# A change to a kernel

A Trainium2 kernel in Tile. Each change is traced through the code before it is run; then its result is given, and at the end why.

## The inputs

From the reference program:

~~~python
D_MODEL = 2048
BATCH = 1
SEQ = 256
DEPTH = 1
HEAD_DIM_A = 64
HQ_A = 16
HKV_A = 4
GQA_GROUP = HQ_A // HKV_A
WINDOW = 128
ROPE_THETA = 10000.0
H_B = 4
DK_B = D_MODEL // 2 // H_B
DV_B = D_MODEL // H_B
GK_RANK = 16
GK_NORMALIZER = 16.0
CHUNK = 64
D_FF = ((8 * D_MODEL // 3 + 255) // 256) * 256
CONV_WIDTH = 3
EPS = 1e-6
Q_A = HQ_A * HEAD_DIM_A
KV_A = HKV_A * HEAD_DIM_A
QK_B = H_B * DK_B
V_B = H_B * DV_B
SPLIT_SIZES = (Q_A, KV_A, KV_A, QK_B, QK_B, V_B, GK_RANK, V_B, D_MODEL, D_MODEL)
IN_COLS = sum(SPLIT_SIZES)
kernel_name = "hybrid_swa_gla_convffn_block"
_drawn_inputs = setup_inputs
def setup_inputs(seed: int = 0) -> dict:
    key = jax.random.key(seed)
    ks = jax.random.split(key, 24)
    def nrm(k, shape, scale):
        return jax.random.normal(k, shape, jnp.float32) * scale
    L, D = DEPTH, D_MODEL
    return {
        "x": nrm(ks[0], (BATCH, SEQ, D), 1.0),
        "c": nrm(ks[1], (BATCH, D), 1.0),
        "positions": jnp.broadcast_to(jnp.arange(SEQ, dtype=jnp.int32), (BATCH, SEQ)),
        "w_mod": nrm(ks[2], (L, D, 6 * D), 0.5 * D ** -0.5),
        "b_mod": nrm(ks[3], (L, 6 * D), 0.02),
        "mix_norm_pre": 1.0 + nrm(ks[4], (L, D), 0.02),
        "mix_norm_post": 1.0 + nrm(ks[5], (L, D), 0.02),
        "w_in": nrm(ks[6], (L, D, IN_COLS), D ** -0.5),
        "attn_sinks": nrm(ks[7], (L, HQ_A), 0.5),
        "w_gk_up": nrm(ks[8], (L, GK_RANK, QK_B), GK_RANK ** -0.5),
        "b_gk": nrm(ks[9], (L, QK_B), 0.1),
        "gla_norm": 1.0 + nrm(ks[10], (L, DV_B), 0.02),
        "w_branch_attn": nrm(ks[11], (L, Q_A, D), Q_A ** -0.5),
        "w_branch_gla": nrm(ks[12], (L, V_B, D), V_B ** -0.5),
        "w_out": nrm(ks[13], (L, D, D), D ** -0.5),
        "ffn_norm_pre": 1.0 + nrm(ks[14], (L, D), 0.02),
        "ffn_norm_post": 1.0 + nrm(ks[15], (L, D), 0.02),
        "w_up": nrm(ks[16], (L, D, 2 * D_FF), D ** -0.5),
        "conv_w": nrm(ks[17], (L, CONV_WIDTH, 2 * D_FF), CONV_WIDTH ** -0.5),
        "conv_b": nrm(ks[18], (L, 2 * D_FF), 0.02),
        "w_down": nrm(ks[19], (L, D_FF, D), D_FF ** -0.5),
    }
def setup_inputs(seed=0):
    import zlib
    import numpy as np
    out = dict(_drawn_inputs(seed))
    spreads = {}
    factors = {'mix_norm_pre': 5.344,
     'mix_norm_post': 8.0,
     'attn_sinks': 200.0,
     'b_gk': 4.575,
     'gla_norm': 8.0,
     'ffn_norm_pre': 20.514,
     'ffn_norm_post': 93.373,
     'conv_b': 22.205}
    for name, (base, spread) in spreads.items():
        noise = np.random.default_rng([zlib.crc32(name.encode()), seed]).standard_normal(out[name].shape)
        drawn = base * np.exp(spread * noise) if base else spread * noise
        out[name] = jnp.asarray(drawn.astype(out[name].dtype))
    for name, factor in factors.items():
        out[name] = (out[name] * factor).astype(out[name].dtype)
    return out
~~~

## The kernel

This version passes the check below. Parts that the changes do not touch are left out, as marked.

~~~python
from contextlib import ExitStack
import numpy as np
import concourse.bass as bass
import concourse.tile as tile
from concourse import mybir
from concourse._compat import with_exitstack
F32 = mybir.dt.float32
F32R = mybir.dt.float32r
I32 = mybir.dt.int32
AF = mybir.ActivationFunctionType
ALU = mybir.AluOpType
AX = mybir.AxisListType
ET = mybir.EngineType
P = 128
D = 2048
KC = D // P
TOK = 256
EPS = 1e-6
NFF = 44
NG = 22
HW = 1024
C_ID, C_INV, C_MASK, C_SCAN = 0, 128, 160, 416
C_END = 672
V_BMOD, V_PRE1, V_POST1, V_PRE2, V_POST2, V_BGK, V_SINK = 0, 96, 112, 128, 144, 160, 168
V_END = 184
W_GN, W_CW, W_CB = 0, 512, 512 + 264
W_END = 512 + 352
@with_exitstack
def block_kernel(ctx: ExitStack, tc: tile.TileContext, x, cvec, pos, idn, cst, vec, vec2, gmask,
# ... lines 30 to 32 left out
    const = ctx.enter_context(tc.tile_pool(name="const", bufs=1))
    big = ctx.enter_context(tc.tile_pool(name="big", bufs=1))
    rawp = ctx.enter_context(tc.tile_pool(name="rawp", bufs=6))
    hip = ctx.enter_context(tc.tile_pool(name="hip", bufs=3))
    lop = ctx.enter_context(tc.tile_pool(name="lop", bufs=3))
    tmp = ctx.enter_context(tc.tile_pool(name="tmp", bufs=6))
    sgp = ctx.enter_context(tc.tile_pool(name="sgp", bufs=3))
    vbp = ctx.enter_context(tc.tile_pool(name="vbp", bufs=2))
    sm = ctx.enter_context(tc.tile_pool(name="sm", bufs=4))
    psp = ctx.enter_context(tc.tile_pool(name="psp", bufs=1, space=bass.MemoryType.PSUM))
    def bank(i):
        return psp.tile([P, 512], F32, name=f"ps{i}", tag=f"b{i}")
    def region(tag, shape, name, dt=F32):
        return big.tile(shape, dt, name=name, tag=tag)
    def t2k():
        return tmp.tile([P, 512], F32, name="t2k", tag="t2k")
    def small(n, tag):
        return sm.tile([P, n], F32, name=tag, tag=tag)
    S = {}
    ident = const.tile([P, P], F32, name="ident")
    nc.sync.dma_start(out=ident, in_=idn)
    ccol = const.tile([P, KC], F32, name="ccol")
# ... lines 55 to 59 left out
    vc = const.tile([P, V_END], F32, name="vc")
    nc.sync.dma_start(out=vc, in_=vec)
    posi = const.tile([P, 2], I32, name="posi")
    cs = const.tile([P, C_END - P], F32, name="cs")
    vc2 = const.tile([P, W_END], F32, name="vc2")
    gm = const.tile([P, P], I32, name="gm")
    sqj = const.tile([P, 512], mybir.dt.bfloat16, name="sqj")
    def late_consts():
        nc.sync.dma_start(out=vc2[:, W_CW:], in_=vec2[:, W_CW:])
        nc.sync.dma_start(out=cs, in_=cst[:, P:])
        nc.sync.dma_start(out=gm, in_=gmask)
        nc.sync.dma_start(out=posi, in_=pos)
    def cc(o, n):
        return cs[:, o - P:o - P + n]
    onec = const.tile([P, 1], F32, name="onec")
    nc.gpsimd.memset(onec, 1.0)
    modc = const.tile([P, 96], F32, name="modc")
    acol = const.tile([P, 32], F32, name="acol")
    gcol = const.tile([P, 32], F32, name="gcol")
    mhalf = const.tile([P, 4], F32, name="mhalf")
    nc.gpsimd.memset(mhalf, -0.5)
    hx = region("H", [P, KC, 2, TOK], "h", F32R)
    h_hi, h_lo = hx[:, :, 0], hx[:, :, 1]
    def rstd_of(ss, n, denom):
        ms = small(n, f"ms{n}")
        nc.vector.tensor_scalar(out=ms, in0=ss, scalar1=1.0 / denom, scalar2=EPS, op0=ALU.mult, op1=ALU.add)
        rs = small(n, f"rs{n}")
        nc.gpsimd.tensor_tensor(rs, ms, mhalf[:, :n], op=ALU.pow)
        return rs
    def diag_of(rs):
        dg = sgp.tile([P, P], F32, name="diag", tag="diag", bufs=2)
        nc.vector.tensor_scalar(out=dg, in0=ident, scalar1=rs, scalar2=None, op0=ALU.mult)
        return dg
# ... lines 93 to 100 left out
        def c_diag(n):
            dg = t2k()
            for j in range(4):
                nc.vector.tensor_scalar(out=dg[:, j * P:(j + 1) * P], in0=ident, scalar1=ccol[:, 4 * n + j:4 * n + j + 1],
                                        scalar2=None, op0=ALU.mult)
            ps = bank(n)
            nc.tensor.matmul(out=ps, lhsT=ones[:, :P], rhs=dg, start=True, stop=True)
            return ps
        def c_copy(n, ps):
            nc.scalar.copy(cact[:, n * 512:(n + 1) * 512], ps)
        def sums(t):
            ssx = small(2, "ssx")
            nc.vector.scalar_tensor_tensor(out=junk[:, t, :HW], in0=xh[:, t, :HW], scalar=1.0, in1=xh[:, t, :HW],
                                           op0=ALU.mult, op1=ALU.mult, accum_out=ssx[:, 0:1])
            nc.scalar.activation(junk[:, t, HW:], xh[:, t, HW:], AF.Square, accum_out=ssx[:, 1:2])
            return ssx
        def scale(ssx):
            ssy = small(1, "ssy")
            nc.vector.tensor_tensor(ssy, ssx[:, 0:1], ssx[:, 1:2], op=ALU.add)
            return diag_of(rstd_of(ssy, 1, float(D)))
# ... lines 121 to 139 left out
    items = []
    def mod_item(idx, post=None):
        items.append(dict(kind="mod", src=wM[idx], n=D, idx=idx, post=post))
    def bias_item(c):
        items.append(dict(kind="bias", src=wS[c], n=D, c=c))
    def w_item(src, n, mm, side=1, hold=None):
        items.append(dict(kind="w", src=src, n=n, mm=mm, side=side, hold=hold))
    def mod_proc(it, half, raw):
# ... lines 148 to 159 left out
    def bias_proc(it, half, raw):
        c = it["c"]
        sh = modc[:, c:c + 1]
        if c == 0 and half == 0:
            S["E"] = region("E", [P, 2, D], "bias_v")
        acc = S["E"][:, 0, half * HW:(half + 1) * HW]
        if c == 0:
            nc.vector.tensor_scalar(out=acc, in0=raw, scalar1=sh, scalar2=None, op0=ALU.mult)
        else:
            nc.vector.scalar_tensor_tensor(out=acc, in0=raw, scalar=sh, in1=acc, op0=ALU.mult, op1=ALU.add)
        if c == KC - 1 and half:
            side.append(bias_side())
    def load(it, half):
        w = min(it["n"], HW)
        raw = rawp.tile([P, HW], F32, name="raw", tag="raw")
        it["raw", half] = raw[:, :w]
        nc.sync.dma_start(out=raw[:, :w], in_=it["src"][:, half * HW:half * HW + w])
    def prep(it, half):
        raw = it.pop(("raw", half))
# ... lines 179 to 187 left out
        else:
            hi = hip.tile([P, HW], F32R, name="hi", tag="hi")
            lo = lop.tile([P, HW], F32R, name="lo", tag="lo")
# ... lines 191 to 196 left out
    side = []
    at_bufs = []
    def side_step(n=1):
        for _ in range(n):
            while side:
                try:
                    next(side[0])
                    break
                except StopIteration:
                    side.pop(0)
    def mm3(o, lh, ll, rh, rl, start, stop):
        nc.tensor.matmul(out=o, lhsT=lh, rhs=rh, start=start, stop=False)
        nc.tensor.matmul(out=o, lhsT=lh, rhs=rl, start=False, stop=False)
        nc.tensor.matmul(out=o, lhsT=ll, rhs=rh, start=False, stop=stop)
    def split_to(hi_ap, lo_ap, src_ap):
        nc.scalar.copy(hi_ap, src_ap)
        nc.vector.tensor_tensor(lo_ap, src_ap, hi_ap.bitcast(F32), op=ALU.subtract)
    def outer_mm(c, n_all, x_of, evac, split=False, mid=None):
        def one(c, t, n, hi, lo):
            xh_, xl_ = x_of()
            i = 4 * t + n
            if c == 0:
                S["acc", i] = bank(i)
            ns = slice((n % 2) * 512, (n % 2 + 1) * 512)
            ts = slice(t * P, (t + 1) * P)
            mm3(S["acc", i], xh_(c)[:, ts], xl_(c)[:, ts], hi[:, ns], lo[:, ns], c == 0, c == n_all - 1)
            if c == n_all - 1:
                evac(t, n, S["acc", i])
        def go(it, half, hi, lo):
            if not split or c < n_all - 3:
                for n in (2 * half, 2 * half + 1):
                    for t in range(2):
                        one(c, t, n, hi, lo)
                return
            for n in (2 * half, 2 * half + 1):
                one(c, 0, n, hi, lo)
            S["held", c, half] = (hi, lo)
            if c == n_all - 1 and half == 1:
                cs_ = range(n_all - 3, n_all)
                for c_, n in [(c_, n) for c_ in cs_ for n in range(4)] if mid else [(c_, n) for n in range(4) for c_ in cs_]:
                    if n == 2 and c_ == n_all - 1 and mid:
                        mid()
                    one(c_, 1, n, *S["held", c_, n // 2])
        return go
    def half_mm(bi, half, hi, lo, x2, nk):
        if half == 0:
            S["hb"] = bank(bi)
        ps = S["hb"]
        for j in range(8):
            c = half * 8 + j
            fs = slice(j * P, (j + 1) * P)
            a = (ps, hi[:, fs], x2[:, c].rearrange("p s t -> p (s t)"))
            b = (ps[:, :TOK], lo[:, fs], x2[:, c, 0])
            for o, w, m in ((a, b) if c < nk - 1 else (b, a)):
                nc.tensor.matmul(out=o, lhsT=w, rhs=m, start=c == 0 and o is ps, stop=c == nk - 1 and o is ps)
        return ps if (half + 1) * 8 == nk else None
    def halves(o, ps, scale=1.0):
        nc.scalar.activation(o, ps[:, TOK:], AF.Copy, scale=scale)
        nc.vector.scalar_tensor_tensor(out=o, in0=ps[:, :TOK], scalar=scale, in1=o, op0=ALU.mult, op1=ALU.add)
        return o
    def make_h1(c):
        def go():
            a = acol[:, c:c + 1]
            nc.vector.scalar_tensor_tensor(out=a, in0=modc[:, 16 + c:17 + c], scalar=1.0,
                                           in1=vc[:, V_PRE1 + c:V_PRE1 + c + 1], op0=ALU.add, op1=ALU.mult)
            nc.scalar.activation(h_hi[:, c], xnT[:, c], AF.Copy, scale=a)
            nc.vector.scalar_tensor_tensor(out=h_lo[:, c], in0=xnT[:, c], scalar=a, in1=h_hi[:, c].bitcast(F32),
                                           op0=ALU.mult, op1=ALU.subtract)
        return go
    def make_h2(c):
        def go():
            ht = t2k()[:, :TOK]
            nc.scalar.activation(ht, xnT[:, c], AF.Identity, scale=acol[:, c:c + 1], bias=modc[:, c:c + 1])
            split_to(h_hi[:, c], h_lo[:, c], ht)
        return go
    def h_of():
        return lambda c: h_hi[:, c], lambda c: h_lo[:, c]
    def evac_1(t, n, ps):
        if t == 0 and n == 0:
            S["C"] = region("C", [P, 4096], "qkv")
            S["qkv"] = S["C"][:, 0:3072].rearrange("p (t n) -> p t n", t=2)
            S["vb", 3] = vbp.tile([P, 2, 512], F32, name="vb", tag="vb")
        dst = S["vb", 3][:, t] if n == 3 else S["qkv"][:, t, n * 512:(n + 1) * 512]
        if t == 0:
            nc.scalar.copy(dst, ps)
        else:
            nc.vector.tensor_copy(dst, ps)
    for c in range(KC):
        mod_item(16 + c, post=make_h1(c))
        w_item(wS[c], D, outer_mm(c, KC, h_of, evac_1), side=0)
    def evac_2(t, n, ps):
        if t == 0 and n == 0:
            S["gs"] = region("A", [P, 2, D], "gs")
        g = S["gs"][:, t, n * 512:(n + 1) * 512]
        nc.scalar.activation(g, ps, AF.Silu)
        nc.vector.tensor_tensor(g, g, vc2[:, W_GN:W_GN + 512], op=ALU.mult)
    for c in range(KC):
        mod_item(c, post=make_h2(c))
        w_item(wOG[c], D, outer_mm(c, KC, h_of, evac_2), side=0)
        if c == 12:
            items[-1]["start"] = lambda: nc.sync.dma_start(out=vc2[:, :W_CW], in_=vec2[:, :W_CW])
    cos2 = const.tile([P, 2, 64], F32, name="cos2")
    sin2 = const.tile([P, 2, 64], F32, name="sin2")
    def rope_tables():
        posf = small(2, "posf")
        nc.vector.tensor_copy(posf, posi)
        tb = t2k()
        ang, kk, r = (tb[:, i * 64:(i + 1) * 64] for i in range(3))
# ... lines 305 to 307 left out
        MAGIC = 12582912.0
# ... lines 309 to 318 left out
        PI = 3.1415925
# ... lines 320 to 327 left out
        nc.vector.tensor_scalar(out=sin2[:, :, 0:32], in0=sin2[:, :, 32:64], scalar1=-1.0, scalar2=None,
                                op0=ALU.mult)
    def gk_mm(it, half, hi, lo):
        ps = bank(0)
        for c in range(KC):
            nc.tensor.matmul(out=ps[:32], lhsT=hi[:, c * 32:(c + 1) * 32], rhs=hx[:, c].rearrange("p s t -> p (s t)"),
                             start=c == 0, stop=c == KC - 1)
        S["bsc"] = bf1[:, 0]
        halves(S["bsc"][:32, 8], ps[:32])
# ... lines 337 to 369 left out
    def qk_mm(f, n):
        def go(it, half, hi, lo):
            if n == 0 and half == 0:
                S["qkb"] = bf1[:, 1]
            ps = half_mm(1 - n % 2, half, hi, lo, hx, KC)
            if ps is None:
                return
            halves(S["qkb"][:, f], ps, 0.0625 if f < 8 else 1.0)
            if n % 4 == 3:
                side.append(gla_scores(n // 4))
        return go
    bias_q = list(range(KC))
    rest = list(range(32, 48)) + list(range(64, 80)) + list(range(48, 64))
    def extra(k=1):
        for _ in range(k):
            if bias_q:
                bias_item(bias_q.pop(0))
            elif rest:
                mod_item(rest.pop(0))
    w_item(wGK, 256, gk_mm, side=0)
# ... lines 390 to 402 left out
    def make_at():
        for i in range(4):
            if i < 2:
                a = S["C"][:, 3072 + 384 * i:3456 + 384 * i].rearrange("p (a b) -> p a b", a=3)
            else:
                a = const.tile([P, 3, P], F32, name=f"at{i}")
            nc.gpsimd.memset(a, 0.0)
            at_bufs.append(a)
# ... lines 411 to 416 left out
        def v4(a):
            return a.rearrange("p (f n c) -> p f n c", f=2, c=64)
        def v3(a):
            return a.rearrange("p (f t) -> p f t", f=2)
# ... lines 421 to 456 left out
        at = at_bufs[h]
# ... lines 458 to 474 left out
    def gla_out(h):
        at = at_bufs[h]
        vb = S["vb", h]
        gs = S["gs"]
        on = []
        ss = small(2, "ssg")
        pss = []
        for t in range(2):
# ... lines 483 to 486 left out
            else:
                nc.tensor.matmul(out=ps, lhsT=at[:, 1], rhs=vb[:, 0], start=True, stop=False)
                nc.tensor.matmul(out=ps, lhsT=at[:, 2], rhs=vb[:, 1], start=False, stop=True)
            o = t2k()
            nc.scalar.activation(o, ps, AF.Square, accum_out=ss[:, t:t + 1])
            on.append(o)
        rs = rstd_of(ss, 2, 512.0)
        for t in range(2):
            nc.vector.scalar_tensor_tensor(out=on[t], in0=pss[t], scalar=rs[:, t:t + 1],
                                           in1=gs[:, t, h * 512:(h + 1) * 512], op0=ALU.mult, op1=ALU.mult)
        yield
        if "ob" not in S:
            S["ob"] = region("BF", [P, 16, 2, TOK], "ob", F32R)
        ob_hi, ob_lo = S["ob"][:, :, 0], S["ob"][:, :, 1]
        for t in range(2):
            pt = bank(6 + t)
            for j in range(4):
                nc.tensor.transpose(pt[:, j * P:(j + 1) * P], on[t][:, j * P:(j + 1) * P], ident)
            split_to(ob_hi[:, 4 * h:4 * h + 4, t * P:(t + 1) * P], ob_lo[:, 4 * h:4 * h + 4, t * P:(t + 1) * P],
                     pt.rearrange("p (j t) -> p j t", t=P))
        S["outs"] = S.get("outs", 0) + 1
        yield
    def drain_outs():
        while S.get("outs", 0) < 4:
            side_step()
    def blk_mm(bi, u):
        def go(it, half, hi, lo):
            if u == 0 and half == 0:
                S["bacc"] = [bank(2 - 2 * (bi % 2)), bank(3 - 2 * (bi % 2))]
            acc = S["bacc"]
            for t in range(2):
                ts = slice(t * P, (t + 1) * P)
                for kk in range(2):
                    c = u * 4 + half * 2 + kk
                    ns = slice(kk * 512, (kk + 1) * 512)
                    mm3(acc[t], h_hi[:, c, ts], h_lo[:, c, ts], hi[:, ns], lo[:, ns], c == 0, c == KC - 1)
            if u < 3 or half == 0:
                return
            if bi == 0:
                v = vbp.tile([P, 2, 512], F32, name="vb", tag="vb")
            else:
                v = S["E"][:, 1, (bi - 1) * 1024:bi * 1024].rearrange("p (t e) -> p t e", t=2)
            S["vb", bi] = v
            for t in range(2):
                nc.scalar.copy(v[:, t], acc[t])
            side.append(gla_out(bi))
            if bi == 2:
                side.append(attn_side())
        return go
    for bi in range(3):
        for u in range(4):
            w_item(wV[bi, u], D, blk_mm(bi, u))
            if u != 1 or bi == 2:
                extra()
    def bias_side():
        on = t2k()[:, :P]
        nc.gpsimd.memset(on, 1.0)
        onr = sgp.tile([P, P], F32R, name="ones", tag="diag", bufs=2)
        nc.scalar.copy(onr, on)
        for pair in ((3, 0), (1, 2)):
            parts = []
            for n in pair:
                hl = [tmp.tile([P, 512], F32R, name="bias_s", tag="t2k") for _ in range(2)]
                split_to(hl[0], hl[1], S["E"][:, 0, n * 512:(n + 1) * 512])
                parts.append(hl)
            yield
            for n, hl in zip(pair, parts):
                ps = bank(4 + n)
                for i in range(2):
                    nc.tensor.matmul(out=ps, lhsT=onr, rhs=hl[i], start=i == 0, stop=i == 1)
                for t in range(2):
                    dst = S["vb", 3][:, t] if n == 3 else S["qkv"][:, t, n * 512:(n + 1) * 512]
                    nc.vector.tensor_tensor(dst, ps, dst, op=ALU.add)
        yield
        yield from gla_out(3)
    def attn_side():
        qkv = S["qkv"]
        S["E2"] = region("E", [P, 4096], "tT")
        tT = S["E2"][:, 0:2560].rearrange("p (c t) -> p c t", t=TOK)
        oa = region("A", [P, 8, 2, TOK], "oa", F32R)
        oa_hi, oa_lo = oa[:, :, 0], oa[:, :, 1]
        S["oa"] = oa
        amask = cc(C_MASK, 256)
        for t in range(2):
            for n in range(3):
                w = 512 if n < 2 else 256
                nh = w // 64
                rw = qkv[:, t, n * 512:n * 512 + w].rearrange("p (h d) -> p h d", d=64)
                s3 = t2k()[:, :w].rearrange("p (h d) -> p h d", d=64)
                cb = cos2[:, t].unsqueeze(1).to_broadcast([P, nh, 64])
                sa = sin2[:, t, 0:32].unsqueeze(1).to_broadcast([P, nh, 32])
                sb = sin2[:, t, 32:64].unsqueeze(1).to_broadcast([P, nh, 32])
                nc.vector.tensor_tensor(s3[:, :, 0:32], rw[:, :, 32:64], sa, op=ALU.mult)
                nc.vector.tensor_tensor(s3[:, :, 32:64], rw[:, :, 0:32], sb, op=ALU.mult)
                nc.vector.tensor_tensor(rw, rw, cb, op=ALU.mult)
                nc.vector.tensor_tensor(rw, rw, s3, op=ALU.add)
            yield
        yield
        for t in range(2):
            for q, (c0, n) in enumerate(((0, 4), (4, 4), (8, 2))):
                pt = bank((6, 7, 2)[q])
                for j in range(n):
                    nc.tensor.transpose(pt[:, j * P:(j + 1) * P], qkv[:, t, (c0 + j) * P:(c0 + j + 1) * P], ident)
                nc.scalar.copy(tT[:, c0:c0 + n, t * P:(t + 1) * P],
                               pt[:, :n * P].rearrange("p (c t) -> p c t", t=P))
            yield
        def scores(g, t):
            gp, par = g // 2, g % 2
            b0 = 64 * par
            nb = t + 1
            nk = P * nb
            hn = 4 // nb
            sc = [t2k() for _ in range(nb)]
            mx = small(4, "mx")
            sk = vc[:, V_SINK + g * 4:V_SINK + g * 4 + 4]
            for u in range(nb):
                ps = bank(2 + u)
                for j in range(hn):
                    jj = u * hn + j
                    nc.tensor.matmul(out=ps[:, j * nk:(j + 1) * nk],
                                     lhsT=tT[b0:b0 + 64, gp * 4 + jj, t * P:(t + 1) * P],
                                     rhs=tT[b0:b0 + 64, 8 + gp, 0:nk], start=True, stop=True)
                for j in range(hn):
                    jj = u * hn + j
                    nc.vector.tensor_tensor_reduce(sc[u][:, j * nk:(j + 1) * nk], ps[:, j * nk:(j + 1) * nk],
                                                   amask[:, 256 - nk:256], 0.125, sk[:, jj:jj + 1], ALU.add, ALU.max,
                                                   mx[:, jj:jj + 1])
            nm = small(4, "nm")
            es = small(4, "es")
            dn = small(4, "dn")
            nc.vector.tensor_scalar(out=nm, in0=mx, scalar1=-1.0, scalar2=None, op0=ALU.mult)
            nc.vector.tensor_tensor(es, sk, mx, op=ALU.subtract)
            nc.scalar.activation(es, es, AF.Exp)
            for jj in range(4):
                sl = sc[jj // hn][:, (jj % hn) * nk:(jj % hn + 1) * nk]
                nc.scalar.activation(sl, sl, AF.Exp, bias=nm[:, jj:jj + 1], accum_out=dn[:, jj:jj + 1])
            nc.vector.tensor_tensor(dn, dn, es, op=ALU.add)
            nc.vector.reciprocal(dn, dn)
            for jj in range(4):
                sl = sc[jj // hn][:, (jj % hn) * nk:(jj % hn + 1) * nk]
                nc.scalar.activation(sl, sl, AF.Copy, scale=dn[:, jj:jj + 1])
            return sc
        def ptrans(g, t, sc):
            nb = t + 1
            nk = P * nb
            hn = 4 // nb
            res = []
            for kb in range(nb):
                ps = bank(4 + kb)
                for jj in range(4):
                    u, j = jj // hn, jj % hn
                    nc.tensor.transpose(ps[:, jj * P:(jj + 1) * P],
                                        sc[u][:, j * nk + kb * P:j * nk + (kb + 1) * P], ident)
                pT = t2k()
                nc.scalar.copy(pT, ps)
                res.append(pT)
            return res
        def pv(g, t, pT):
            gp, par = g // 2, g % 2
            b0 = 64 * par
            nb = t + 1
            ps = bank(6 + (g * 2 + t) % 2)
            for kb in range(nb):
                nc.tensor.matmul(out=ps[b0:b0 + 64, :], lhsT=qkv[:, kb, 1280 + g * 64:1280 + (g + 1) * 64],
                                 rhs=pT[kb], start=(kb == 0), stop=(kb == nb - 1))
            ha = oa_hi[b0:b0 + 64, gp * 4:(gp + 1) * 4, t * P:(t + 1) * P]
            la = oa_lo[b0:b0 + 64, gp * 4:(gp + 1) * 4, t * P:(t + 1) * P]
            split_to(ha, la, ps[b0:b0 + 64, :].rearrange("p (j t) -> p j t", t=P))
        order = [(g, t) for g in range(4) for t in range(2)]
        sc_q, pt_q = [], []
        for s in range(len(order) + 2):
            if s >= 2:
                pv(*pt_q.pop(0))
            if 1 <= s <= len(order):
                g, t, sc = sc_q.pop(0)
                pt_q.append((g, t, ptrans(g, t, sc)))
            if s < len(order):
                g, t = order[s]
                sc_q.append((g, t, scores(g, t)))
            yield
            yield
    def gate_mm(f, br, bi):
        def go(it, half, hi, lo):
            ps = half_mm(bi, half, hi, lo, hx, KC)
            if ps is None:
                return
            sg = sgp.tile([P, TOK], F32, name="sg", tag="sg")
            nc.scalar.activation(sg, halves(sg, ps), AF.Sigmoid)
            S["sg", br, f] = sg
        return go
    def tb(f):
        if f < 8:
            if ("tb", f // 4) not in S:
                S["tb", f // 4] = vbp.tile([P, 4, TOK], F32, name="tb", tag="vb")
            return S["tb", f // 4][:, f % 4]
        t_, o_ = (S["C"], 3072 + (f - 8) * TOK) if f < 12 else (S["E2"], 2560 + (f - 12) * TOK)
        return t_[:, o_:o_ + TOK]
    def ob_mm(f, bi):
        def go(it, half, hi, lo):
            ps = half_mm(bi, half, hi, lo, S["ob"], KC)
            if ps is None:
                return
            o = halves(tb(f), ps)
            nc.vector.tensor_tensor(o, o, S.pop(("sg", 1, f)), op=ALU.mult)
        return go
    def oa_mm(f, bi):
        def go(it, half, hi, lo):
            ps = half_mm(bi, half, hi, lo, S["oa"], 8)
            if f == 0:
                mg = region("BF", [P, 2, 16, TOK], "mg", F32R)
                S["mgd"] = mg[:, 0], mg[:, 1]
            sg = S.pop(("sg", 0, f))
            sa = halves(sgp.tile([P, TOK], F32, name="sa", tag="sg"), ps)
            nc.vector.tensor_tensor(sg, sa, sg, op=ALU.mult)
            nc.vector.tensor_tensor(sg, sg, tb(f), op=ALU.add)
            split_to(S["mgd"][0][:, f], S["mgd"][1][:, f], sg)
        return go
    seq = [("g", 0), ("g", 1)]
    for f in range(16):
        seq += ([("g", f + 2)] if f < 14 else []) + [("o", f)]
    for u, (kind, f) in enumerate(seq):
        if kind == "g":
            w_item(wGB[f], D, gate_mm(f, 1, u % 2), side=2 if u == 1 else 1)
        else:
            w_item(wBB[f], D, ob_mm(f, u % 2))
            if f == 0:
                items[-1]["start"] = drain_outs
        if u >= 3 and u % 4:
            extra()
    for f in range(16):
        w_item(wGA[f], D, gate_mm(f, 0, (2 * f) % 4))
        if f == 10:
            items[-1]["start"] = lambda: side.append(resid_side())
        w_item(wBA[f], 1024, oa_mm(f, (2 * f + 1) % 4))
        extra()
    def bcast_row(key, cols, banks):
        on = t2k()[:, :P]
        nc.gpsimd.memset(on, 1.0)
        onr = sgp.tile([P, P], F32R, name="ones", tag="diag", bufs=2)
        nc.scalar.copy(onr, on)
        sp = small(32, "sp")
        hc, lc = sp[:, :16].bitcast(F32R), sp[:, 16:].bitcast(F32R)
        split_to(hc, lc, cols)
        for n in range(4):
            if n % 2 == 0:
                S[key, n // 2] = vbp.tile([P, 1024], F32, name="row", tag="vb")
            ps = bank(banks[n % len(banks)])
            dgs = []
            for part in (0, 16):
                dg = tmp.tile([P, 512], F32R, name="dgr", tag="t2k")
                nc.vector.tensor_tensor(dg.rearrange("p (c q) -> p c q", q=P), ident.unsqueeze(1).to_broadcast([P, 4, P]),
                                        sp[:, part + 4 * n:part + 4 * n + 4].unsqueeze(2).to_broadcast([P, 4, P]),
                                        op=ALU.mult)
                dgs.append(dg)
            yield
            for i, dg in enumerate(dgs):
                nc.tensor.matmul(out=ps, lhsT=onr, rhs=dg, start=i == 0, stop=i == 1)
            nc.scalar.copy(S[key, n // 2][:, (n % 2) * 512:(n % 2 + 1) * 512], ps)
    def row(key, n):
        return S[key, n // 2][:, (n % 2) * 512:(n % 2 + 1) * 512]
    def resid_side():
        nc.vector.tensor_tensor(gcol[:, 0:16], modc[:, 32:48], vc[:, V_POST1:V_POST1 + 16], op=ALU.mult)
        yield from bcast_row("g1r", gcol[:, 0:16], (4, 5, 6, 7))
        yield
    def load_x():
        S["xr"] = region("E", [P, 2, D], "xr")
        for t in range(2):
            nc.sync.dma_start(out=S["xr"][:, t], in_=x[t])
    def g2_side():
        nc.vector.tensor_tensor(gcol[:, 16:32], modc[:, 80:96], vc[:, V_POST2:V_POST2 + 16], op=ALU.mult)
        yield from bcast_row("g2r", gcol[:, 16:32], (4, 5, 6, 7))
        yield
    def rstd4(ss):
        jk, ms, rs = small(4, "r4j"), small(1, "r4m"), small(1, "r4r")
        nc.vector.tensor_scalar(out=jk, in0=ss, scalar1=1.0 / D, scalar2=EPS, op0=ALU.mult, op1=ALU.add, accum_out=ms)
        nc.gpsimd.tensor_tensor(rs, ms, mhalf[:, :1], op=ALU.pow)
        return rs
    def evac_out(t, n, ps):
        if n == 0:
            if t == 0:
                S["x1"] = region("A", [P, 2, D], "x1")
            S["ss4"] = small(4, "ss4")
            S["yg"] = []
        nc.scalar.activation(sqj, ps, AF.Square, accum_out=S["ss4"][:, n:n + 1])
        yg = t2k()
        nc.vector.tensor_tensor(yg, ps, row("g1r", n), op=ALU.mult)
        S["yg"].append(yg)
        if n < 3:
            return
        rs = rstd4(S["ss4"])
        if t == 1:
            h2_act(0, 2)
            h2_hi(0, 2)
        x1, xr = S["x1"][:, t], S["xr"][:, t]
        ss = small(4, "ss4")
        for n in range(4):
            ns = slice(n * 512, (n + 1) * 512)
            nc.vector.scalar_tensor_tensor(out=x1[:, ns], in0=S["yg"][n], scalar=rs, in1=xr[:, ns], op0=ALU.mult,
                                           op1=ALU.add)
            nc.scalar.activation(sqj, x1[:, ns], AF.Square, accum_out=ss[:, n:n + 1])
        if t == 1:
            h2_lo_(0, 2)
# ... lines 789 to 796 left out
    def h2_first():
        nc.vector.scalar_tensor_tensor(out=acol[:, 16:32], in0=modc[:, 64:80], scalar=1.0,
                                       in1=vc[:, V_PRE2:V_PRE2 + 16], op0=ALU.add, op1=ALU.mult)
        S["h2x"] = region("H", [P, KC, 2, TOK], "h2", F32R)
        S["h2"] = S["h2x"][:, :, 0], S["h2x"][:, :, 1]
        for n in range(4):
            h2_mm(0, n)
        for n in range(2):
            h2_act(0, n)
            h2_hi(0, n)
            h2_lo_(0, n)
    def h2_second():
        wm = bank(7)
        for _ in range(40):
            nc.tensor.matmul(out=wm[:, :TOK], lhsT=S["mgd"][0][:, 0, :P], rhs=S["mgd"][0][:, 0], start=True, stop=True)
        for n in range(4):
            h2_mm(1, n)
        for n in range(4):
            h2_act(1, n)
            h2_hi(1, n)
            h2_lo_(1, n)
    def h2_mm(t, n):
        pt = bank(4 * t + n)
        S["h2p", t, n] = pt
        for j in range(4):
            c = 4 * n + j
            nc.tensor.matmul(out=pt[:, j * P:(j + 1) * P], lhsT=S["x1"][:, t, c * P:(c + 1) * P], rhs=S["dg", t],
                             start=True, stop=True)
    def h2_act(t, n):
        ht = t2k()
        S["h2t", t, n] = ht
        pt = S["h2p", t, n]
        for j in range(3):
            c = 4 * n + j
            nc.scalar.activation(ht[:, j * P:(j + 1) * P], pt[:, j * P:(j + 1) * P], AF.Identity,
                                 scale=acol[:, 16 + c:17 + c], bias=modc[:, 48 + c:49 + c])
    def h2_hi(t, n):
        ht, pt = S["h2t", t, n], S["h2p", t, n]
        c = 4 * n + 3
        nc.vector.tensor_scalar(out=ht[:, 3 * P:], in0=pt[:, 3 * P:], scalar1=acol[:, 16 + c:17 + c],
                                scalar2=modc[:, 48 + c:49 + c], op0=ALU.mult, op1=ALU.add)
        nc.vector.tensor_copy(S["h2"][0][:, 4 * n:4 * n + 4, t * P:(t + 1) * P],
                              ht.rearrange("p (j t) -> p j t", t=P))
    def h2_lo_(t, n):
        hv = S["h2"][0][:, 4 * n:4 * n + 4, t * P:(t + 1) * P]
        nc.vector.tensor_tensor(S["h2"][1][:, 4 * n:4 * n + 4, t * P:(t + 1) * P],
                                S["h2t", t, n].rearrange("p (j t) -> p j t", t=P), hv.bitcast(F32), op=ALU.subtract)
    def mg_of():
        return lambda c: S["mgd"][0][:, c], lambda c: S["mgd"][1][:, c]
    for c in range(KC):
        w_item(wO[c], D, outer_mm(c, KC, mg_of, evac_out, True, h2_first),
               hold={KC - 3: ("H", True, 0), KC - 2: ("C", True, 0)}.get(c))
        items[-1]["wo"] = c
        if c == 2:
            items[-1]["start"] = load_x
        if c in (0, 1, 2, 4, 5, 6, 8, 10, 12):
            extra()
    assert not rest and not bias_q
    act = {}
    def act_hi(i):
        return act["a"][:, i] if i < 16 else act["c"][:, i - 16]
    def act_lo(i):
        return act["b"][:, i] if i < 16 else act["c"][:, 8 + i - 16]
    def up_mm(i, part, gi):
        def go(it, half, hi, lo):
            if part == 0 and gi == 0 and half == 0:
                ab = region("BF", [P, 2, 16, TOK], "act_ab", F32R)
                act["a"], act["b"] = ab[:, 0], ab[:, 1]
                act["c"] = region("E", [P, 16, TOK], "act_c", F32R)
            ps = half_mm(2 * (gi % 2) + part, half, hi, lo, S["h2x"], KC)
            if ps is None:
                return
            if part == 0:
                S["z"] = t2k()
            z = S["z"][:, part * TOK:(part + 1) * TOK]
            f = part * NFF + i
            w0, w1, w2 = (vc2[:, W_CW + k * 88 + f:W_CW + k * 88 + f + 1] for k in range(3))
            u = halves(sgp.tile([P, TOK], F32, name="u", tag="sg"), ps)
            nc.scalar.activation(z, u, AF.Identity, scale=w2, bias=vc2[:, W_CB + f:W_CB + f + 1])
            nc.vector.scalar_tensor_tensor(out=z[:, 1:], in0=u[:, 0:TOK - 1], scalar=w1, in1=z[:, 1:],
                                           op0=ALU.mult, op1=ALU.add)
            nc.vector.scalar_tensor_tensor(out=z[:, 2:], in0=u[:, 0:TOK - 2], scalar=w0, in1=z[:, 2:],
                                           op0=ALU.mult, op1=ALU.add)
            if part == 0:
                nc.scalar.activation(z, z, AF.Silu)
            else:
                zg = S["z"][:, 0:TOK]
                nc.vector.tensor_tensor(z, z, zg, op=ALU.mult)
                split_to(act_hi(gi), act_lo(gi), z)
        return go
    def evac_y1(t, n, ps):
        if t == 0 and n == 0:
            S["y1"] = region("C", [P, 2, D], "y1")
        dst = S["y1"][:, t, n * 512:(n + 1) * 512]
        if t:
            nc.vector.tensor_copy(dst, ps)
        else:
            nc.scalar.copy(dst, ps)
    def evac_y2(t, n, ps):
# ... lines 896 to 899 left out
        def gate(m):
            yg = t2k()
            (nc.gpsimd if m < 2 + t else nc.vector).tensor_tensor(yg, y1[:, m * 512:(m + 1) * 512], row("g2r", m),
                                                                  op=ALU.mult)
            S["yg"].append(yg)
        ns = slice(n * 512, (n + 1) * 512)
        nc.vector.tensor_tensor(y1[:, ns], ps, y1[:, ns], op=ALU.add)
        nc.scalar.activation(sqj, y1[:, ns], AF.Square, accum_out=S["ss4"][:, n:n + 1])
        gate(n)
        if n < 3:
            return
        rs = rstd4(S["ss4"])
        for n in range(4):
            ns = slice(n * 512, (n + 1) * 512)
            y = y1[:, ns]
            nc.vector.scalar_tensor_tensor(out=y, in0=S["yg"][n], scalar=rs, in1=S["x1"][:, t, ns], op0=ALU.mult,
                                           op1=ALU.add)
            nc.sync.dma_start(out=out[t * P:(t + 1) * P, ns], in_=y)
    g2m = list(range(80, 96))
    for grp in range(2):
        for gi in range(NG):
            i = grp * NG + gi
            w_item(wU[i], D, up_mm(i, 0, gi))
            if grp == 0 and gi == 0:
                items[-1]["start"] = h2_second
                items[-1]["up0"] = True
            if grp == 1 and gi == 2:
                items[-1]["start"] = lambda: side.append(g2_side())
            w_item(wU[NFF + i], D, up_mm(i, 1, gi))
        for gi in range(NG):
            w_item(wD[grp * NG + gi], D, outer_mm(gi, NG, lambda: (act_hi, act_lo), evac_y2 if grp else evac_y1, bool(grp)),
                   hold={NG - 3: ("H", True, 0), NG - 2: ("H", False, 4)}.get(gi) if grp else None)
            if grp == 0 and gi % 4:
                mod_item(g2m.pop(0))
    assert not g2m
    LD, PR = 6, 3
    parts = []
    for k, it in enumerate(items):
        nh = -(-it["n"] // HW)
        parts += [(it, hf, hf == nh - 1) for hf in range(nh)]
    n = len(parts)
    loaded = 0
    late = []
    S["prep_up"] = lambda: prep(*late.pop(0)[:2])
    for q in range(n + PR):
        if q >= PR:
            it, hf, last = parts[q - PR]
            if hf == 0 and "start" in it:
                it["start"]()
            if it["kind"] == "w":
                it["mm"](it, hf, *it.pop(("w", hf)))
                if last:
                    side_step(it["side"])
        if q < n:
            while loaded < min(q + LD, n):
                load(*parts[loaded][:2])
                loaded += 1
            if q >= PR and it.get("wo") == KC - 1:
                late.append(parts[q])
            else:
                prep(*parts[q][:2])
        if q >= PR and "up0" in it and hf == 0:
            for pt in late:
                prep(*pt[:2])
    assert not side
def _pack_a(w):
    k, f = w.shape
    return np.ascontiguousarray(w.reshape(k // P, P, f // P, P).transpose(2, 1, 0, 3)).reshape(f // P, P, k)
def _arrays(inp):
    g = {k: np.asarray(v) for k, v in inp.items()}
    f32 = np.float32
    w_in = g["w_in"][0]
    a = {}
    a["x"] = np.ascontiguousarray(g["x"][0].reshape(2, P, D))
    a["cvec"] = np.ascontiguousarray(g["c"].reshape(KC, P).T)
    a["pos"] = np.ascontiguousarray(g["positions"][0].reshape(2, P).T)
    cst = np.zeros((P, C_END), f32)
    cst[:, C_ID:C_ID + P] = np.eye(P, dtype=f32)
    cst[:, C_INV:C_INV + 32] = (10000.0 ** (-np.arange(0, 64, 2, dtype=np.float64) / 64)).astype(f32)
    i = np.arange(P)[:, None]
    j = np.arange(2 * P)[None]
    dist = P + i - j
    cst[:, C_MASK:C_MASK + 256] = np.where((dist >= 0) & (dist < P), 0.0, -1e30)
    cst[:, C_SCAN:C_SCAN + TOK] = (np.arange(TOK) % 64 != 0)
    a["cst"] = cst
    a["idn"] = np.ascontiguousarray(cst[:, C_ID:C_ID + P])
    def cols(v):
        return v.reshape(-1, P).T
    a["vec"] = np.ascontiguousarray(np.concatenate(
        [cols(g["b_mod"][0]), cols(g["mix_norm_pre"][0]), cols(g["mix_norm_post"][0]), cols(g["ffn_norm_pre"][0]),
         cols(g["ffn_norm_post"][0]), cols(g["b_gk"][0]), np.broadcast_to(g["attn_sinks"][0], (P, 16))], axis=1))
    a["vec2"] = np.ascontiguousarray(np.concatenate(
        [np.broadcast_to(g["gla_norm"][0], (P, 512))] + [cols(g["conv_w"][0][k]) for k in range(3)]
        + [cols(g["conv_b"][0])], axis=1))
    jj, ii = np.arange(P)[:, None], np.arange(P)[None]
    a["gmask"] = ((jj <= ii) & (jj // 64 == ii // 64)).astype(np.int32)
    a["wgkup"] = np.ascontiguousarray(g["w_gk_up"][0].reshape(16, 2, 512).transpose(1, 0, 2))
    a["wM"] = np.ascontiguousarray(g["w_mod"][0].T).reshape(96, P, D)
    heads = [(2 * gp + par) * 4 + jj for gp in range(2) for jj in range(4) for par in range(2)]
    qcols = np.concatenate([np.arange(h * 64, h * 64 + 64) for h in heads])
    scols = np.concatenate([qcols, np.arange(1024, 1536), np.arange(5120, 5632)])
    a["wS"] = np.ascontiguousarray(w_in[:, scols]).reshape(16, P, D)
    a["wGK"] = np.ascontiguousarray(w_in[:, 5632:5648].reshape(16, P, 16).transpose(1, 0, 2)).reshape(P, 256)
    a["wQK"] = _pack_a(w_in[:, 1536:3584])
    a["wV"] = np.stack([w_in[:, o:o + 512].reshape(4, 4, P, 512).transpose(0, 2, 1, 3).reshape(4, P, D)
                        for o in (3584, 4096, 4608)])
    a["wOG"] = np.ascontiguousarray(w_in[:, 5648:7696]).reshape(16, P, D)
    a["wGA"] = _pack_a(w_in[:, 7696:9744])
    a["wGB"] = _pack_a(w_in[:, 9744:11792])
    a["wBA"] = _pack_a(g["w_branch_attn"][0][qcols])
    a["wBB"] = _pack_a(g["w_branch_gla"][0])
    a["wO"] = np.ascontiguousarray(g["w_out"][0]).reshape(16, P, D)
    a["wU"] = _pack_a(g["w_up"][0])
    a["wD"] = np.ascontiguousarray(g["w_down"][0]).reshape(NFF, P, D)
    return a
_ORDER = ["x", "cvec", "pos", "idn", "cst", "vec", "vec2", "gmask", "wgkup", "wM", "wS", "wOG", "wGK", "wQK", "wV",
          "wGA", "wGB", "wBA", "wBB", "wO", "wU", "wD"]
def kernel(**inputs):
    import concourse.bacc as _bacc
    from concourse.bass_utils import run_bass_kernel_spmd as _run
    nc = _bacc.Bacc("TRN2", target_bir_lowering=False, num_devices=1)
    arrs = _arrays(inputs)
    arrays, args = {}, []
    for name in _ORDER:
        v = arrs[name]
        arrays[f"in_{name}_dram"] = v
        args.append(nc.dram_tensor(f"in_{name}_dram", v.shape, mybir.dt.from_np(v.dtype), kind="ExternalInput").ap())
    o = nc.dram_tensor("out_0_dram", (TOK, D), F32, kind="ExternalOutput").ap()
    with tile.TileContext(nc) as tc:
        block_kernel(tc, *args, o)
    r = _run(nc, [arrays], core_ids=[0])
    return r.results[0]["out_0_dram"].reshape(1, TOK, D)
~~~

## The check

Each version is built for the chip and then run in the instruction-level simulator with its race detector on. The run must end, and the outputs must be finite and agree with the reference within bounds. A version can fail by a data race, a semaphore race, a deadlock, NaN or inf, wrong values, a read of memory that it has not written, or a refusal by the build. The simulator fills memory that was never written with NaN and refuses most reads of bytes that still belong to an earlier tile. Tile gives a tile its slot at its first write; tiles of one tag take their slots in the order in which the code first writes them, while other ready work may be reordered; a deadlock over slots is found when the kernel is built.

## Change 1, to the kernel above

~~~diff
--- before.py
+++ after.py
@@ -665,60 +665,79 @@
                 sc_q.append((g, t, scores(g, t)))
             yield
             yield
-    def gate_mm(f, br, bi):
+    def tok_mm(x_of, u, nk, banks, evac):
         def go(it, half, hi, lo):
-            ps = half_mm(bi, half, hi, lo, hx, KC)
-            if ps is None:
-                return
-            sg = sgp.tile([P, TOK], F32, name="sg", tag="sg")
-            nc.scalar.activation(sg, halves(sg, ps), AF.Sigmoid)
-            S["sg", br, f] = sg
+            if u == 0 and half == 0:
+                S["tacc"] = [bank(i) for i in banks]
+            xh_, xl_ = x_of()
+            for t in range(2):
+                ts = slice(t * P, (t + 1) * P)
+                for kk in range(2):
+                    c = u * 4 + half * 2 + kk
+                    ns = slice(kk * 512, (kk + 1) * 512)
+                    mm3(S["tacc"][t], xh_(c)[:, ts], xl_(c)[:, ts], hi[:, ns], lo[:, ns], c == 0, c == nk - 1)
+                if c == nk - 1:
+                    evac(t, S["tacc"][t])
         return go
-    def tb(f):
-        if f < 8:
-            if ("tb", f // 4) not in S:
-                S["tb", f // 4] = vbp.tile([P, 4, TOK], F32, name="tb", tag="vb")
-            return S["tb", f // 4][:, f % 4]
-        t_, o_ = (S["C"], 3072 + (f - 8) * TOK) if f < 12 else (S["E2"], 2560 + (f - 12) * TOK)
-        return t_[:, o_:o_ + TOK]
-    def ob_mm(f, bi):
-        def go(it, half, hi, lo):
-            ps = half_mm(bi, half, hi, lo, S["ob"], KC)
-            if ps is None:
-                return
-            o = halves(tb(f), ps)
-            nc.vector.tensor_tensor(o, o, S.pop(("sg", 1, f)), op=ALU.mult)
+    def tb(n):
+        if ("tb", n) not in S:
+            if n in (1, 2):
+                S["tb", n] = vbp.tile([P, 2, 512], F32, name="tb", tag="vb")
+            else:
+                S["tb", n] = (S["C"][:, 3072:4096] if n == 0 else S["E2"][:, 2560:3584]).rearrange("p (t e) -> p t e", t=2)
+        return S["tb", n]
+    def gb_evac(n):
+        return lambda t, ps: nc.scalar.activation(tb(n)[:, t], ps, AF.Sigmoid)
+    def ob_evac(n):
+        return lambda t, ps: nc.vector.tensor_tensor(tb(n)[:, t], ps, tb(n)[:, t], op=ALU.mult)
+    def ga_evac(n):
+        def go(t, ps):
+            S["sg", t] = t2k()
+            nc.scalar.activation(S["sg", t], ps, AF.Sigmoid)
         return go
-    def oa_mm(f, bi):
-        def go(it, half, hi, lo):
-            ps = half_mm(bi, half, hi, lo, S["oa"], 8)
-            if f == 0:
+    def oa_evac(n):
+        def go(t, ps):
+            if n == 0 and t == 0:
                 mg = region("BF", [P, 2, 16, TOK], "mg", F32R)
                 S["mgd"] = mg[:, 0], mg[:, 1]
-            sg = S.pop(("sg", 0, f))
-            sa = halves(sgp.tile([P, TOK], F32, name="sa", tag="sg"), ps)
-            nc.vector.tensor_tensor(sg, sa, sg, op=ALU.mult)
-            nc.vector.tensor_tensor(sg, sg, tb(f), op=ALU.add)
-            split_to(S["mgd"][0][:, f], S["mgd"][1][:, f], sg)
+            sg = S["sg", t]
+            nc.vector.tensor_tensor(sg, ps, sg, op=ALU.mult)
+            nc.vector.tensor_tensor(sg, sg, tb(n)[:, t], op=ALU.add)
+            side.append(mg_side(n, t, sg))
         return go
-    seq = [("g", 0), ("g", 1)]
-    for f in range(16):
-        seq += ([("g", f + 2)] if f < 14 else []) + [("o", f)]
-    for u, (kind, f) in enumerate(seq):
-        if kind == "g":
-            w_item(wGB[f], D, gate_mm(f, 1, u % 2), side=2 if u == 1 else 1)
-        else:
-            w_item(wBB[f], D, ob_mm(f, u % 2))
-            if f == 0:
-                items[-1]["start"] = drain_outs
-        if u >= 3 and u % 4:
-            extra()
-    for f in range(16):
-        w_item(wGA[f], D, gate_mm(f, 0, (2 * f) % 4))
-        if f == 10:
-            items[-1]["start"] = lambda: side.append(resid_side())
-        w_item(wBA[f], 1024, oa_mm(f, (2 * f + 1) % 4))
-        extra()
+    def mg_side(n, t, sg):
+        pt = bank(4 + t)
+        for j in range(4):
+            nc.tensor.transpose(pt[:, j * P:(j + 1) * P], sg[:, j * P:(j + 1) * P], ident)
+        hl = [m[:, 4 * n:4 * n + 4, t * P:(t + 1) * P] for m in S["mgd"]]
+        split_to(*hl, pt.rearrange("p (j t) -> p j t", t=P))
+        yield
+    def ob_of():
+        return lambda c: S["ob"][:, c, 0], lambda c: S["ob"][:, c, 1]
+    def oa_of():
+        return lambda c: S["oa"][:, c, 0], lambda c: S["oa"][:, c, 1]
+    k = 0
+    for n in range(4):
+        for u in range(8):
+            if u < 4:
+                w_item(wGB[n, u], D, tok_mm(h_of, u, KC, (0, 1), gb_evac(n)), side=2 if k == 1 else 1)
+            else:
+                w_item(wBB[n, u - 4], D, tok_mm(ob_of, u - 4, KC, (0, 1), ob_evac(n)))
+                if k == 4:
+                    items[-1]["start"] = drain_outs
+            if k >= 3 and k % 4:
+                extra()
+            k += 1
+    for n in range(4):
+        for u in range(6):
+            if u < 4:
+                w_item(wGA[n, u], D, tok_mm(h_of, u, KC, (0, 1), ga_evac(n)), side=2 if u < 2 else 1)
+            else:
+                w_item(wBA[n, u - 4], D, tok_mm(oa_of, u - 4, 8, (2, 3), oa_evac(n)))
+            if n == 2 and u == 3:
+                items[-1]["start"] = lambda: side.append(resid_side())
+            if u < 4:
+                extra()
     def bcast_row(key, cols, banks):
         on = t2k()[:, :P]
         nc.gpsimd.memset(on, 1.0)
@@ -746,7 +765,7 @@
         return S[key, n // 2][:, (n % 2) * 512:(n % 2 + 1) * 512]
     def resid_side():
         nc.vector.tensor_tensor(gcol[:, 0:16], modc[:, 32:48], vc[:, V_POST1:V_POST1 + 16], op=ALU.mult)
-        yield from bcast_row("g1r", gcol[:, 0:16], (4, 5, 6, 7))
+        yield from bcast_row("g1r", gcol[:, 0:16], (6, 7))
         yield
     def load_x():
         S["xr"] = region("E", [P, 2, D], "xr")
@@ -965,6 +984,10 @@
 def _pack_a(w):
     k, f = w.shape
     return np.ascontiguousarray(w.reshape(k // P, P, f // P, P).transpose(2, 1, 0, 3)).reshape(f // P, P, k)
+def _pack_b(w):
+    k, f = w.shape
+    return np.ascontiguousarray(w.reshape(k // 512, 4, P, f // 512, 512).transpose(3, 0, 2, 1, 4)).reshape(
+        f // 512, k // 512, P, D)
 def _arrays(inp):
     g = {k: np.asarray(v) for k, v in inp.items()}
     f32 = np.float32
@@ -1001,13 +1024,12 @@
     a["wS"] = np.ascontiguousarray(w_in[:, scols]).reshape(16, P, D)
     a["wGK"] = np.ascontiguousarray(w_in[:, 5632:5648].reshape(16, P, 16).transpose(1, 0, 2)).reshape(P, 256)
     a["wQK"] = _pack_a(w_in[:, 1536:3584])
-    a["wV"] = np.stack([w_in[:, o:o + 512].reshape(4, 4, P, 512).transpose(0, 2, 1, 3).reshape(4, P, D)
-                        for o in (3584, 4096, 4608)])
+    a["wV"] = _pack_b(w_in[:, 3584:5120])
     a["wOG"] = np.ascontiguousarray(w_in[:, 5648:7696]).reshape(16, P, D)
-    a["wGA"] = _pack_a(w_in[:, 7696:9744])
-    a["wGB"] = _pack_a(w_in[:, 9744:11792])
-    a["wBA"] = _pack_a(g["w_branch_attn"][0][qcols])
-    a["wBB"] = _pack_a(g["w_branch_gla"][0])
+    a["wGA"] = _pack_b(w_in[:, 7696:9744])
+    a["wGB"] = _pack_b(w_in[:, 9744:11792])
+    a["wBA"] = _pack_b(g["w_branch_attn"][0][qcols])
+    a["wBB"] = _pack_b(g["w_branch_gla"][0])
     a["wO"] = np.ascontiguousarray(g["w_out"][0]).reshape(16, P, D)
     a["wU"] = _pack_a(g["w_up"][0])
     a["wD"] = np.ascontiguousarray(g["w_down"][0]).reshape(NFF, P, D)
~~~

### Trace

1. The diff, hunk by hunk.
 - `tok_mm` replaces `gate_mm`, `ob_mm`, `oa_mm`. It holds two [128,512] accumulators, banks (0,1) or (2,3), over several items.
 - `tb(n)` becomes four 1024-column blocks: n=0 in `S["C"][:, 3072:4096]`, n=1,2 in tag `vb` (2 slots), n=3 in `S["E2"][:, 2560:3584]`.
 - `ga_evac` keeps two `t2k` tiles (6 slots) until `oa_evac` and a new generator `mg_side`. That generator transposes in bank 4+t and splits into `S["mgd"]`.
 - New item loops: 32 items for GB/BB, 24 for GA/BA, with new `side` counts.
 - `resid_side` uses banks (6,7) in place of (4,5,6,7).
 - Host: `_pack_b` for wV, wGA, wGB, wBA, wBB.

2. Host packing. `w.reshape(k//512, 4, P, f//512, 512)` has axes (u, chunk, p, n, e), and `transpose(3, 0, 2, 1, 4)` gives (n, u, p, chunk, e). wGA is [4,4,128,2048] and wBA, with k=1024, is [4,2,128,2048]. wV has 1536 columns, so it is [3,4,128,2048], equal to the old stack. Chunk c=4u+2·half+kk sits at columns (2·half+kk)·512, as `tok_mm` reads it. This closes.

3. `tok_mm` trips. u=0, half 0 gives c=0,1; u=2, half 1 gives c=10,11; u=3, half 1 gives c=14,15, where `c == nk - 1` calls `evac`. For `oa`, u−4 runs over 0,1, so c ends at 7 = nk−1. The first matmul of each bank has `start=c == 0` and covers all 512 columns. Each group has its own bank, so the zero-region rule on the Trainium skill's PSUM page cannot clear a neighbour.

4. Operands. `gb_evac` and `ga_evac` are ScalarE reads of PSUM with SBUF outputs. `ob_evac` and `oa_evac` are VectorE with one PSUM input each. Transposes in `mg_side` have F32 input, identity and output. `hl` is [128,4,128], and so is the rearranged `pt`. All are legal.

5. Extras. GB/BB gives k=3..31 without multiples of 4, so 22; GA gives 4·4=16. The old loops gave 22 and 16, so `assert not rest and not bias_q` is unaffected.

6. Is C[3072:3840], which holds `at_bufs` 0 and 1, overwritten before use? `tb(0)` is first written at k=3 in `gb_evac`, before `drain_outs` at k=4. From `blk_mm(0, 3)` up to k=2 the steps are 1+4+4+1+2+1=13. `gla_out(0)` takes two steps and `gla_out(1)` needs one for its matmuls, so up to 10 steps of backlog are tolerated. The bodies of `gk_side` and `gla_scores` are left out, so their yields cannot be counted. This stays open as a possible fault only.

7. Slots of `vb`. `tb(1)` is written at n=1, after `drain_outs`, so `vb` 3 and `vb` 0 have had all their reads issued. `tb(1)` and `tb(2)` take those two. The two `row` tiles of `g1r` come next. Row 0 is first written by `resid_side` after `wBA[2,0]`, and needs the slot of `tb(1)`, last read in `oa_evac(1)`, already issued. Row 1 is written at n=2 of `bcast_row`, after GA(3,0), and needs `tb(2)`, last read at `oa_evac(2)` in item BA(2,5). That also precedes it, so this closes.

8. Is `attn_side` finished before `oa` is read? It has 25 segments, and its last `pv` is in segment 24. At the latest `drain_outs` ends in `gla_out(2)`, so segment 1 falls by k=4 and segment 24 by k=27. BA starts after k=31, and E2 exists long before `tb(3)`. Its banks are 2 to 7, against 0 and 1 for `tok_mm`. Closed.

9. `t2k` during `resid_side`. It is appended at the start of GA(2,3). Segment 1 runs after that item with `sg` 0, `sg` 1 and two `dgr` live, plus the brief `on`. Segment 2 follows BA(2,4), segment 3 BA(2,5), segments 4 and 5 GA(3,0). `side=2` at GA(3,1) then runs `mg_side(2,0)` and `mg_side(2,1)`. At most five named tiles are live together, under 6; `mod_proc` is partly left out. The new `sg` of n=3 is written at GA(3,3), after both. Closed on the printed lines.

10. Where do the last two `mg_side` generators run? At BA(3,5), half 1, `evac` is called for t=0 and t=1, and `side.append(mg_side(n, t, sg))` queues (3,0) and (3,1). That item has the default `side=1`. The queue is otherwise empty, because `mg_side(2,1)` ended by GA(3,2). One step runs `mg_side(3,0)` as far as its yield. `mg_side(3,1)` is left.

11. The next `w` item is `wO[0]`. The driver calls `it["mm"]` for both halves and only then `side_step(it["side"])`. `outer_mm` at c=0 does `S["acc", i] = bank(i)` with i=4t+n. `if not split or c < n_all - 3` holds (0 < 13), so both t are run. Half 0 writes banks 0, 4, 1, 5; half 1 writes 2, 6, 3, 7. All eight banks now carry accumulators, which last until their `evac_out` at c=15.

12. The step after `wO[0]` pops `mg_side(3,0)` and enters `mg_side(3,1)`: `pt = bank(4 + t)` is bank 5, tag `b5`, in a pool of `bufs=1`. The accumulator (t=1, n=1) has the tag's only slot, since its first write came earlier in the code. `pt` needs that accumulator's release, which follows its last reader, `evac_out(1, 1, ...)`.

13. Can that reader run without `pt`? It needs the c=12..15 matmuls for t=1 on bank 5. They read `S["mgd"][0][:, c]` and `[1][:, c]` at token columns 128:256. For chunks 12 to 15 of t=1 those bytes are written by `split_to(*hl, ...)` of `mg_side(3,1)` with 4n=12, and its source is `pt`. The writes precede those matmuls in the code, so the read-after-write edges are tracked.

 The cycle is: `pt` write → release of acc 5 → evac at c=15 → matmuls c=12..15 → `split_to` → `pt` write. Reordering ready work cannot help, because the tag's first-write order is fixed.

14. Could an unseen line run the queue earlier? The append happens in the final half of BA(3,5), and the printed driver then makes exactly one step. Between that and the c=0 matmuls only load, prep and mod work intervene; the left-out parts of `prep` and `mod_proc` are not guessed at. In the former code nothing needed banks 4 to 7 at this point, because `oa_mm` split straight into `mgd` without a side generator.

15. Remaining: `mg_side(3,0)` takes bank 4 after BA(3,5), before `wO[0]`, so acc 4 just waits for its copy. `resid_side` on banks 6 and 7 ends by GA(3,1).

16. Weighing. Step 6 is a possible wrong value that depends on unseen yields. Steps 10 to 13 give a slot cycle on `b5` that holds for every schedule, and it is found when the kernel is built, ahead of any value. The forecast is a deadlock.

Verdict before the run: it deadlocks (chance of passing: 4 in 100).

### Result

The version deadlocked.

~~~text
DeadlockException: Deadlock detected!
Tile ps5_6515 (needed by I-6516, InstMatmult from kernel.py::711) is waiting for a slot of tag 'b5' of pool 'psp' (bufs=1); all of that tag's slots are held by ps5_6491.
Tile hi_6574 (needed by I-6576, InstTensorCopy from kernel.py::212) is waiting for a slot of tag 'hi' (without tag= or offset=, a tile's tag is its name) of pool 'hip' (bufs=3); all of that tag's slots are held by hi_6524, hi_6530, hi_6568.
Tile raw_6625 (needed by I-6626, InstDMACopy from kernel.py::176) is waiting for a slot of tag 'raw' (without tag= or offset=, a tile's tag is its name) of pool 'rawp' (bufs=6); all of that tag's slots are held by raw_6522, raw_6550, raw_6566, raw_6572, raw_6578, raw_6619.
If the tiles on a line above must be live at the same time, raise bufs= for their tag or give some of them another tag.
  line 1050, in kernel: with tile.TileContext(nc) as tc:
~~~

## Trying a fix

Steps 10 to 13 found this fault: `ps5_6515` is the `pt` of `mg_side(3, 1)` on `b5`, `ps5_6491` the `wO` accumulator holding it; the `hi` and `raw` lines follow from that stall. Both last generators must be issued before `wO[0]`, so the final `wBA` item needs two side steps.

~~~diff
--- before.py
+++ after.py
@@ -734,5 +734,6 @@
                 w_item(wGA[n, u], D, tok_mm(h_of, u, KC, (0, 1), ga_evac(n)), side=2 if u < 2 else 1)
             else:
-                w_item(wBA[n, u - 4], D, tok_mm(oa_of, u - 4, 8, (2, 3), oa_evac(n)))
+                w_item(wBA[n, u - 4], D, tok_mm(oa_of, u - 4, 8, (2, 3), oa_evac(n)),
+                       side=2 if n == 3 and u == 5 else 1)
             if n == 2 and u == 3:
                 items[-1]["start"] = lambda: side.append(resid_side())
~~~

The first step runs `mg_side(3, 0)` to its yield; the second exhausts it and runs `mg_side(3, 1)` to its own. Banks 4 and 5 are then written and read in code order before `wO[0]` claims them. `resid_side` and both `mg_side(2, ...)` have ended by then, and no tile is added. The main remaining risk is step 6: `tb(0)` could overwrite `at_bufs` early, depending on left-out yields. Chance of passing: 85 in 100.

The patched version passed the check.

The run confirms the cure: the build ends and the outputs agree; the patched version was not run on a chip. "must be issued before `wO[0]`" holds for the banks that half 0 takes, 4 and 5 among them; with a bank that half 1 takes, between the halves would do. The printed lines call for no other mend.

## Why change 1 failed

In a pool with `bufs=1`, a tag's tiles take turns in code order, so a bank needed to produce an accumulator's own operands has to be claimed before that accumulator claims it. The rule comes from Tile's fixed first-write order. Before the change, `oa_mm` wrote `S["mgd"]` within its own item, so no bank was wanted to produce it once `wO[0]` had begun.

On a chip. The build stops while the instructions are being ordered, so no program exists and nothing reaches a chip.

The trace in hindsight. Steps 10 to 13 decided it; the bank order 0, 4, 1, 5 of step 11 recounts correctly. Step 6 rested on left-out lines: its 13 steps recount as 1+4+4+1+2+1, with 3 needed by `gla_out(0)` and the start of `gla_out(1)`. The patched version leaves `tb(0)` and `drain_outs` where they were, and its outputs agree with the reference, so the run gives no sign of the early overwrite that step 6 feared, although the left-out yields remain uncounted. Its pass likewise shows no fault from step 8's start of `attn_side` or step 9's `t2k` count.

To carry over. When work is deferred to a side queue and needs a PSUM bank with one slot, count the queue steps left before the next phase claims that bank, and check whether the accumulator that takes it needs the deferred result.
